# A change to a kernel

A Trainium2 kernel in raw Bass. Each change is traced through the code before it is run; then its result is given, and at the end why.

## The inputs

From the reference program:

~~~python
D_MODEL = 1024
BATCH = 1
SEQ = 256
DEPTH = 2
DEC_BATCH = 8
DEC_SEQ = 4
PAST_LEN = 2048
PAGE_SIZE = 128
N_META = 16
CONV_WIDTH = 31
D_CONV = D_MODEL
N_HEADS = D_MODEL // 64
QK_NOPE = 64
QK_ROPE = 32
V_HEAD = 64
KV_LORA = 4 * QK_NOPE
Q_LORA = D_MODEL // 2
ROPE_BASE = 10000.0
Q_BLOCK = 128
D_FF = 2816
N_EXPERTS = 8
TOP_K = 2
D_EXPERT = 7 * D_MODEL // 2
N_CONV_LAYERS = (DEPTH + 1) // 2
N_ATTN_LAYERS = DEPTH // 2
N_DENSE_LAYERS = (DEPTH + 1) // 2
N_MOE_LAYERS = DEPTH // 2
ALPHA = (2.0 * DEPTH) ** 0.25
BETA = (8.0 * DEPTH) ** -0.25
SM_SCALE = (QK_NOPE + QK_ROPE) ** -0.5
LN_EPS = 1e-5
RMS_EPS = 1e-6
kernel_name = 'conformer_mla_hybrid_decode_step'
~~~

The reference program's inputs, by name, type and shape:

~~~text
x_prompt: float32 [1, 256, 1024]
x_sample: float32 [8, 4, 1024]
state_conv: float32 [1, 8, 30, 1024]
cache_ckv: float32 [1, 160, 128, 256]
cache_krope: float32 [1, 160, 128, 32]
page_table: int32 [8, 16]
meta_tokens: float32 [16, 1024]
conv_w_in: float32 [1, 1024, 2048]
conv_b_in: float32 [1, 2048]
conv_w_dw: float32 [1, 31, 1024]
conv_b_dw: float32 [1, 1024]
conv_ln_g: float32 [1, 1024]
conv_ln_b: float32 [1, 1024]
conv_w_out: float32 [1, 1024, 1024]
mla_w_in: float32 [1, 1024, 800]
mla_g_q: float32 [1, 512]
mla_g_kv: float32 [1, 256]
mla_w_uq: float32 [1, 512, 16, 96]
mla_w_uk: float32 [1, 256, 16, 64]
mla_w_uv: float32 [1, 256, 16, 64]
mla_w_out: float32 [1, 16, 64, 1024]
ffn_w_gu: float32 [1, 1024, 5632]
ffn_w_down: float32 [1, 2816, 1024]
moe_w_router: float32 [1, 1024, 8]
moe_w_gu: float32 [1, 8, 1024, 7168]
moe_w_down: float32 [1, 8, 3584, 1024]
ln_g: float32 [2, 2, 1024]
ln_b: float32 [2, 2, 1024]
~~~

## The kernel

This version passes the check below. Parts that the changes do not touch are left out, as marked.

~~~python
from contextlib import ExitStack
import numpy as np
import concourse.bass as bass
from concourse import mybir
F32 = mybir.dt.float32
F32R = mybir.dt.float32r
I32 = mybir.dt.int32
ALU = mybir.AluOpType
ACT = mybir.ActivationFunctionType
AX = mybir.AxisListType.X
P = 128
D = 1024
DC = D // P
SEQ, N_META, DEC_B, DEC_T = 256, 16, 8, 4
# ... lines 15 to 18 left out
PAGES = PAST // PAGE
TAPS = 31
HIST = TAPS - 1
HEADS, NOPE, ROPE, VH = 16, 64, 32, 64
# ... lines 23 to 26 left out
NEXP, DEXP = 8, 3584
# ... lines 28 to 34 left out
TAIL = T - TAIL0
# ... lines 36 to 38 left out
SLOTS = P
MAX_JOBS = 12
WIDE = 1024
STEPS = -(-DEXP // WIDE)
HALVES = [min(WIDE, DEXP - WIDE * s) // 512 for s in range(STEPS)]
JOB_UNITS = 6 * sum(HALVES)
RAW, SPLIT = 6, 3
UNIT = 2048
AHEAD = 2
# ... lines 48 to 52 left out
U_MOUT = U_UQ + 4
U_MOE = U_MOUT + 4
# ... lines 55 to 61 left out
    def add(kind, s):
        first[kind, s] = len(order)
        order.extend((kind, s, part) for part in range(2 * HALVES[s]))
# ... lines 65 to 79 left out
NEXT_AFTER = last_unit("up", STEPS - 1)
HALF = SLOTS // 2
FIRST_JOBS = 3
# ... lines 83 to 89 stand in the diff
        for key in pattern:
            if left.get(key):
                seq.append(left[key].pop(0))
        assert not any(left.values())
    for h in range(2 * STEPS - 1):
        stages = {"g": ("gate", "H", h), "u": ("up", "H", h)}
        if h:
            stages["y"] = ("down",) + small[h - 1]
        add("gygyuyuy", stages)
        seq.append(("turn", "H", h, 0))
# ... lines 100 to 135 stand in the diff
assert VEC_ROWS <= P
def rope_tables():
    half = ROPE // 2
# ... lines 139 to 144 left out
def build(nc, x_prompt, x_sample, state_conv, cache_ckv, cache_krope, page_table, meta_tokens,
# ... lines 146 to 153 left out
    def place(name, off, shape, dt=F32):
        size = int(np.prod(shape[1:])) * 4
        assert base + off + size <= limit, (name, off, size)
        return nc.alloc_sbuf_tensor_at(name, shape, dt, offset=base + off)
    def sem(name):
        return ctx.enter_context(nc.semaphore(name))
    class Region:
        def __init__(self, start, end):
            self.at, self.end = start, end
        def __call__(self, name, shape, dt=F32):
            t = place(name, self.at, shape, dt)
            self.at += int(np.prod(shape[1:])) * 4
            self.at = -(-self.at // 32) * 32
            assert self.at <= self.end, (name, self.at, self.end)
            return t
    KB = 1024
    ACTV = T * DC * 4
# ... lines 171 to 177 stand in the diff
    x_lo = place("x_lo", A0 + 2 * ACTV, [P, DC, T], F32R)
    work = place("work", A0 + 3 * ACTV, [P, DC, T])
    sq = place("sq", A0 + 4 * ACTV, [P, DC, T])
    Z0 = A0 + 5 * ACTV
    LIM = limit - base
    cst = Region(Z0, LIM)
    ident = cst("ident", [P, P])
    ones = cst("ones", [P, P])
    before = cst("before", [P, P])
# ... lines 187 to 195 left out
    Z = cst.at
# ... lines 197 to 201 left out
    gate = cv("gate", [P, 2, T])
# ... lines 203 to 277 left out
    mo = Region(Z, LIM)
    xt = mo("xt", [P, 3, D])
# ... lines 280 to 304 left out
    jobi = mo("jobi", [P, MAX_JOBS + 2], I32)
    slot_i = mo("slot_i", [P, 2, 2, 3], I32)
    xt_hi = place("xt_hi", mo.at, [P, 3, D], F32R)
# ... lines 308 to 318 stand in the diff
    sg = me("sg", [P, WIDE])
    picks = place("picks", me.at, [P, 3, PLACES], F32R)
    hh = me("hh", [P, WIDE])
    xrow = me("xrow", [P, D])
    y_row = me("y_row", [P, D])
# ... lines 324 to 337 stand in the diff
    last_t = place("last_t", A0 + 5632, [P, 3, SLOTS])
    comb = place("comb", A0 + 7168, [P, 3 * P])
    zrow = place("zrow", A0 + 4 * ACTV + 1024, [P, D])
    y_tok = [xt[:, 0], xt[:, 1], xt[:, 2], half_p[:], sg_p[:], hh_p[:]]
    rows_in = nc.dram_tensor("rows_in", [(MAX_JOBS + 1) * SLOTS, D], F32, kind="Internal").ap()
    rows_out = nc.dram_tensor("rows_out", [(MAX_JOBS + 1) * SLOTS, D], F32, kind="Internal").ap()
    ps = ctx.enter_context(nc.psum_tensor("ps", [P, 8, 512], F32))
# ... lines 345 to 356 left out
    hist_turned = sem("hist_turned")
    hist_copied = sem("hist_copied")
    x_ld = sem("x_ld")
# ... lines 360 to 365 stand in the diff
    group_free = sem("group_free")
    gate_ready = sem("gate_ready")
    xpose = sem("xpose")
# ... lines 369 to 417 left out
    rt_act = sem("rt_act")
    rt_const = sem("rt_const")
# ... lines 420 to 428 stand in the diff
    y_st = sem("y_st")
    slots_ready = sem("slots_ready")
    rows_lo = sem("rows_lo")
    rows_sent = sem("rows_sent")
    rows_ld = sem("rows_ld")
# ... lines 434 to 456 left out
    def block_unit(u, w, kc0, nk, c0, n=256):
# ... lines 458 to 487 left out
    def raw_target(u):
        return 32 * (u // RAW + 1)
    def moe_slot_base(s):
        return 32 * len([u for u in range(U_MOE) if u % RAW == s])
# ... lines 492 to 498 stand in the diff
        if u == ROPE_U:
            o = out[:, 0:UNIT].rearrange("p (c a r b n) -> p c a r b n", c=8, a=2, r=4, b=2)
# ... lines 501 to 523 left out
    def tail_values(to, i):
        a, q = divmod(i, 2)
        rows = slice(VH * a, VH * a + VH)
# ... lines 527 to 529 left out
    def turned(s):
        if s < STEPS - 1:
# ... lines 532 to 560 stand in the diff
        return c + 4 if c < 3 else 2 * c + 2
    def windows(m):
        a = u_s[:, m]
        return bass.AP(tensor=a.tensor, offset=a.offset, ap=[a.ap[0], [HIST + DEC_T, DEC_B], [1, DEC_T], [1, TAPS]])
    def tap_row(m):
        return w_dw[:, m].unsqueeze(1).unsqueeze(1).broadcast_to([P, DEC_B, DEC_T, TAPS])
    def page_of(engine, s, p):
        at = slice(s * PAGES + p, s * PAGES + p + 1) if isinstance(s, int) else bass.ds(s * PAGES + p, 1)
        return engine.value_load(pages[0:1, at], min_val=0, max_val=cache_ckv.shape[1] - 1)
    @block.sync
    def _(sp):
        xt = [(xtok[0:N_META, 0], meta_tokens), (xtok[N_META:P, 0], x_prompt[0, 0:P - N_META]),
# ... lines 573 to 575 left out
        for o, i in xt:
            sp.dma_start(o, i).then_inc(x_ld, 16)
        def load(u):
            if u >= RAW:
                sp.wait_ge(lo_done, u - RAW + 1)
            for o, i in unit_loads(u):
                sp.dma_start(o, i).then_inc(raw_ready[u % RAW], 16)
        load(0)
        load(1)
        half = HIST * 4
# ... lines 586 to 617 left out
        sp.wait_ge(p_vc, PAIRS + 1)
        fetch(numbers, 1)
        with sp.Fori(1, DEC_B // 2) as it:
            for b in range(2):
                numbers = page_numbers(it * 2 + b)
                sp.wait_ge(s_pv, it * 2 + (b - 1))
                fetch(numbers, b)
        def gate_src(e):
            v = e_gu[bass.ds(e, 1)].rearrange("e p c n -> p (e c) n")
            def src(kind, s, part, half=False):
                n, nk = (512, 4) if half else (512 * HALVES[s], 4 // HALVES[s])
                c0 = (512 if half else WIDE) * s + (DEXP if kind == "up" else 0)
# ... lines 630 to 637 left out
        def fetch_unit(to, src, ready):
            sp.dma_start(to.rearrange("p (c n) -> p c n", n=512 if src.shape[-1] == 512 else WIDE), src).then_inc(ready, 16)
        sp.wait_ge(ranked, 1)
        gates, downs = {}, {}
        for i, x in enumerate("HAB"):
# ... lines 643 to 668 stand in the diff
        sp.dma_start(y_prompt[0, P - N_META:2 * P - N_META], acc[:, 1]).then_inc(stores, 16)
        sp.wait_ge(fin_out, 3)
        sp.dma_start(y_prompt[0, 2 * P - N_META:SEQ], acc[0:QT, 2]).then_inc(stores, 16)
        sp.dma_start(y_sample.rearrange("b t d -> (b t) d"), acc[QT:TAIL, 2]).then_inc(stores, 16)
    @block.gpsimd
    def _(pool):
        nc.gpsimd.memset(ident[:], 1.0).then_inc(consts_made, 1)
# ... lines 676 to 686 left out
        pool.wait_ge(unit_used, U_MIN)
# ... lines 688 to 734 left out
        pool.wait_ge(slots_ready, 1)
        for b, (t0, n) in enumerate(TB):
# ... lines 737 to 758 stand in the diff
                pool.indirect_dma_start(out=y_tok[2 * b + o][0:n], out_offset=None, in_=rows_out,
                                        in_offset=bass.IndirectOffsetOnAxis(ap=slot_i[0:n, 1, o, b:b + 1], axis=0)
                                        ).then_inc(y_back, 16)
    @block.scalar
    def _(act):
# ... lines 764 to 776 left out
        def split(u, it=None, late=False):
# ... lines 778 to 780 left out
            act.wait_ge(raw_ready[u % RAW], raw_target(u) + (0 if it is None else it * 32))
            if u >= SPLIT:
                act.wait_ge(unit_used, extra + (u - SPLIT + 1))
# ... lines 784 to 795 left out
        def clear_rows(i):
            if i == 0:
                act.wait_ge(zrow_made, 1)
            to = [rows_in[SLOTS * b:SLOTS * b + SLOTS] for b in range(MAX_JOBS + 1)]
# ... lines 800 to 922 left out
        for q, bank in enumerate(WUK_BANKS):
            last = nc.scalar.activation(wukT[:, 2 * q:2 * q + 2], ps[:, bank, :].rearrange("p (j r) -> p j r", j=2), ACT.Copy)
        last.then_inc(mla_act, 1)
        for q, bank in enumerate(K_BANKS):
# ... lines 927 to 982 left out
        for i in range(4):
            at, of = tail_values(x_hi, i)
# ... lines 985 to 994 left out
        for i in range(6):
# ... lines 996 to 999 left out
            nc.scalar.activation(xt[0:n, b, 512 * hf:512 * hf + 512], ps[0:n, ROW_BANKS[i], :], ACT.Copy).then_inc(rt_act, 1)
        act.wait_ge(rt_dve, 1)
        nc.scalar.activation(tk[:, 3], tk[:, 2], ACT.Exp).then_inc(rt_act, 1)
        def y_out(j):
            act.wait_ge(unit_used, j * JOB_UNITS + (FIRST_JOBS * JOB_UNITS + U_MOE))
            act.wait_ge(y_st, j * 16 + ZERO_STORES * 16)
            nc.scalar.activation(y_row[:], ps[:, 4:6, :].rearrange("p b n -> p (b n)"), ACT.Copy).then_inc(m_yc, 1)
            act.wait_ge(m_yc, j + 1)
            act.dma_start(rows_out[bass.ds(j * SLOTS + 5 * HALF, SLOTS)], y_row[:]).then_inc(y_st, 16)
        def rows_upper(n, bank):
            act.wait_ge(m_g, n)
            nc.scalar.activation(g_hi[:], ps[:, bank:bank + 2, :].rearrange("p b (c s) -> p (b c) s", s=SLOTS), ACT.Copy).then_inc(m_gh, 1)
        def split_moe(k, j):
            u = U_MOE + k
            act.wait_ge(raw_ready[u % RAW], moe_raw_target(RAW + k, j))
# ... lines 1015 to 1077 stand in the diff
                    split_moe(k + AHEAD, j)
                if k == 1:
                    y_out(j)
                if last and k == last_unit("gate", STEPS - 1) + 2:
                    nc.scalar.activation(lastw[:, 11, 0:1], eps[:, 0:1], ACT.Sqrt)
                if k - 1 in SILU_AFTER:
                    s = SILU_AFTER[k - 1]
                    act.wait_ge(unit_used, j * JOB_UNITS + (FIRST_JOBS * JOB_UNITS + U_MOE + k))
                    nc.scalar.activation(sg[:, 0:512 * HALVES[s]], ps[:, 0:HALVES[s], :].rearrange("p b n -> p (b n)"), ACT.Silu
                                         ).then_inc(m_sg, 1)
                if k - 1 in TURN_AFTER:
                    s = TURN_AFTER[k - 1]
                    act.wait_ge(m_hT, j * STEPS + (s + 1))
                    to, of = turned(s)
                    nc.scalar.activation(hT_hi[:, to], of, ACT.Copy).then_inc(m_hTc, 1)
                if k - 1 == NEXT_AFTER and not last:
                    rows_upper(j + 2, 6)
                if k - 1 == NEXT_AFTER and last:
                    act.wait_ge(last_pe, 1)
                    nc.scalar.activation(comb[:], ps[:, 6, 0:3 * P], ACT.Copy).then_inc(last_act, 1)
# ... lines 1098 to 1116 left out
    def _(v):
        V = nc.vector
# ... lines 1119 to 1548 left out
        key, rank_e, heavy, light, sign, over, more, plain, dyn, first_row, limit_, shift = [ex[:, i] for i in range(12)]
        square, by_first, tokens = [P, NEXP, NEXP], [P, FIRST_JOBS, NEXP], [P, 3, NEXP]
        chain(V.scalar_tensor_tensor(out=key, in0=counts, scalar=float(NEXP), in1=eidx[:], op0=ALU.mult, op1=ALU.subtract))
# ... lines 1552 to 1559 left out
        mark(V.scalar_tensor_tensor(out=over, in0=sign, scalar=-float(HALF), in1=counts, op0=ALU.mult, op1=ALU.add))
# ... lines 1561 to 1563 left out
        mark(V.scalar_tensor_tensor(out=first_row, in0=rank_e, scalar=-float(NEXP - 2), in1=light, op0=ALU.add, op1=ALU.mult))
        chain(V.tensor_scalar(limit_, sign, float(HALF), float(SLOTS), ALU.mult, ALU.add))
        mark(V.scalar_tensor_tensor(out=jobs[:], in0=over, scalar=float(SLOTS), in1=more, op0=ALU.is_gt, op1=ALU.add))
        mark(V.scalar_tensor_tensor(out=first_row, in0=heavy, scalar=2.0, in1=first_row, op0=ALU.mult, op1=ALU.add))
        chain(V.scalar_tensor_tensor(out=key, in0=plain, scalar=float(4 * T), in1=limit_, op0=ALU.mult, op1=ALU.add))
# ... lines 1569 to 1576 left out
        chain(V.scalar_tensor_tensor(out=first_row, in0=first_row, scalar=float(HALF), in1=dyn, op0=ALU.mult, op1=ALU.add))
# ... lines 1578 to 1590 left out
        def job_table():
# ... lines 1592 to 1597 left out
            V.tensor_copy(jobi[:], jobf[:]).then_inc(table_ready, 1)
# ... lines 1599 to 1606 left out
                            ).then_inc(m_gl, 1)
        def gathered_lower(c):
# ... lines 1609 to 1639 stand in the diff
                acc_start(k - 4)
            if k == 7:
                weights()
            if k == TABLE_AT:
                v.wait_ge(table_ready, 1)
# ... lines 1645 to 1677 stand in the diff
            chain(V.tensor_scalar(minus_row[:, 0:1], jobf[:, MAX_JOBS:MAX_JOBS + 1], -float(SLOTS), -float(5 * HALF), ALU.mult, ALU.add))
            chain(V.tensor_scalar(pick_no, tk[:, 6:8], minus_row[:, 0:1], float(SLOTS), ALU.add, ALU.add))
            mark(V.scalar_tensor_tensor(out=pick_w, in0=pick_no, scalar=0.0, in1=tk[:, 4:6], op0=ALU.is_ge, op1=ALU.mult))
# ... lines 1681 to 1695 left out
        def job(j, last=False):
            for k in range(JOB_UNITS):
# ... lines 1698 to 1716 left out
                if k - 1 in TURN_AFTER:
                    s = TURN_AFTER[k - 1]
                    v.wait_ge(m_hTc, j * STEPS + (s + 1))
                    to, of = turned(s)
# ... lines 1721 to 1756 left out
    def _(pe):
# ... lines 1758 to 2068 left out
        def page_scores(s, b, g):
# ... lines 2070 to 2073 left out
            nc.tensor.matmul(ps[:, bank, q0:q0 + 4 * NQ], kr4[:, g % 2], qsr[b][:].rearrange("p a q -> p (a q)"), start=True, stop=False,
                             skip_group_check=True)
            for p in range(4):
                out = ps[:, bank, q0 + NQ * p:q0 + NQ * p + NQ]
                for c in range(RC):
                    m = nc.tensor.matmul(out, kt[:, g % 2, p, P * c:P * c + P], qs[b][:, c], start=False, stop=c == RC - 1,
                                         skip_group_check=True)
# ... lines 2081 to 2097 left out
        def turn_outputs(s):
# ... lines 2099 to 2101 left out
            nc.tensor.matmul(ps[:, 5, 2 * NQ:3 * NQ], o_sb[:, LORA:LORA + 1].broadcast_to([P, P]), fold[:], start=True, stop=True,
                             skip_group_check=True).then_inc(s_fin, 1)
# ... lines 2104 to 2135 left out
        for h in range(HEADS):
            r0 = VH * (h % 2)
            bank, c0 = (h % 4) // 2 + 4 * (h % 2), TAIL * (h // 4)
# ... lines 2139 to 2171 left out
            m.then_inc(m_g, 1)
        def split_product(out, hi, lo, wh, wl, start, stop):
# ... lines 2174 to 2182 stand in the diff
            for b, (t0, n) in enumerate(TB):
                if c == 0:
                    pe.wait_ge(rt_dve, b + 2)
# ... lines 2186 to 2189 left out
            m.then_inc(f_gt, 1)
        def gather_lower(c):
            if c >= 3:
                pe.wait_ge(f_gl, c - 2)
# ... lines 2194 to 2198 left out
            m.then_inc(f_gt, 1)
        def gather(c):
            gather_upper(c)
            gather_lower(c)
        pe.wait_ge(rt_act, 1)
        idle(27, ROW_BANKS[0])
        pe.wait_ge(rt_act, 6)
        for c in range(3):
            gather_upper(c)
# ... lines 2208 to 2265 stand in the diff
            for k, (kind, s, part) in enumerate(ORDER):
                u = U_MOE + k
                n = HALVES[s]
                if k == 0:
                    pe.wait_ge(m_gl, j + 1)
                if kind == "gate" and part == 0 and s >= 1:
                    pe.wait_ge(m_sg, j * STEPS + s)
                if kind == "up" and part == 0 and s >= 1:
                    pe.wait_ge(m_h, j * STEPS + s)
                if kind == "down" and part == 0:
# ... lines 2276 to 2282 stand in the diff
                        hi, lo = hT_hi[:, (8 if s == STEPS - 1 else 0) + c], hT_lo[:, (8 if s == STEPS - 1 else 0) + c]
                        start, stop = s == 0 and c == 0, s == STEPS - 1 and c == 4 * n - 1
                    else:
# ... lines 2286 to 2288 left out
                    wh, wl = w_hi[:, u % SPLIT, 512 * i:512 * i + 512], w_lo[:, u % SPLIT, 512 * i:512 * i + 512]
# ... lines 2290 to 2293 left out
                        m.then_inc(last_pe, 1)
                m.then_inc(unit_used, 1)
                if k in TURN_AFTER:
# ... lines 2297 to 2303 stand in the diff
                    m.then_inc(m_hT, 1)
                if k == NEXT_AFTER:
                    pe.wait_ge(m_hTl, j * STEPS + (STEPS - 1))
                if k == NEXT_AFTER and not last:
                    pe.wait_ge(rows_ld, j * 16 + 32)
# ... lines 2309 to 2349 left out
~~~

## The check

Each version is built for the chip and then run in the instruction-level simulator with its race detector on. The run must end, and the outputs must be finite and agree with the reference within bounds. A version can fail by a data race, a semaphore race, a deadlock, NaN or inf, wrong values, a read of memory that it has not written, or a refusal by the build. The simulator fills memory that was never written with NaN and refuses most reads of bytes that still belong to an earlier tile.

## Change 1, to the kernel above

~~~diff
--- before.py
+++ after.py
@@ -83,7 +83,7 @@
 def wide(x, s):
     return 1 if x == "H" else HALVES[s]
 def first_jobs_schedule():
-    small = [(x, d) for d in range(STEPS) for x in "AB"]
+    small = [(x, d) for x in "AB" for d in range(STEPS)]
     seq = []
     def add(pattern, stages):
         left = {key: [stage + (part,) for part in range(2 * wide(*stage[1:]))] for key, stage in stages.items()}
@@ -100,36 +100,37 @@
         add("aaaadbbbbd", {"a": ("gate",) + small[h], "b": ("up",) + small[h], "d": ("down", "H", h)})
         seq.append(("turn",) + small[h] + (0,))
     x, d = small[-1]
-    add("aabbyy", {"a": ("gate", x, d), "b": ("up", x, d), "y": ("down", "A", d)})
+    add("aayybbyy", {"a": ("gate", x, d), "b": ("up", x, d), "y": ("down",) + small[-2]})
     seq += [("turn", x, d, 0), ("rows", x, d, 0)]
     add("yy", {"y": ("down", x, d)})
     return seq
 FIRST_SEQ = first_jobs_schedule()
 FIRST_UNITS = [unit for unit in FIRST_SEQ if unit[0] in ("gate", "up", "down")]
 assert len(FIRST_UNITS) == FIRST_JOBS * JOB_UNITS
-GATES, UPS, DOWNS, TURNS, DOWN_N, TURN_N = {}, {}, {}, {}, {}, {}
+GATES, UPS, DOWNS, TURNS = {}, {}, {}, {}
+TURN_N, TURNED_BEFORE = {}, {}
 at_unit = 0
 for kind_, x_, s_, part_ in FIRST_SEQ:
     if kind_ in ("gate", "up", "down"):
+        TURNED_BEFORE[at_unit] = (len([q for q in TURN_N if q[0] == "H"]), len([q for q in TURN_N if q[0] != "H"]))
         at_unit += 1
         if part_ == 2 * wide(x_, s_) - 1:
             {"gate": GATES, "up": UPS, "down": DOWNS}[kind_][at_unit - 1] = (x_, s_)
-        if kind_ == "down" and part_ == 0:
-            DOWN_N[x_, s_] = len(DOWN_N)
     if kind_ == "turn":
         TURNS[at_unit - 1] = (x_, s_)
-        TURN_N[x_, s_] = len(TURN_N)
+        TURN_N[x_, s_] = len([q for q in TURN_N if (q[0] == "H") == (x_ == "H")])
     if kind_ == "rows":
         ROWS_AFTER = at_unit - 1
+SMALL_N = {key: i for i, key in enumerate(q for q in GATES.values() if q[0] != "H")}
+SPLIT_NO = {k: i for i, k in enumerate(k for k, unit in enumerate(FIRST_UNITS) if unit[1] == "H")}
+SPLIT_FIRST = len(SPLIT_NO)
 SWITCH = len(FIRST_UNITS) - RAW
-F_RAW, F_HI = 5, 4
+F_RAW, F_SPLIT = 8, 2
 TABLE_AT = 8
-HI_SWITCH = SWITCH - RAW
 PLACES = 5 * HALF
-assert SWITCH % RAW == 0 and JOB_UNITS % RAW == 0
-PACKED = {"H": 0, "A": 1, "B": 2}
-LAST_DOWN = {"H": DOWN_N["H", 2 * STEPS - 2], "A": DOWN_N["A", STEPS - 1], "B": DOWN_N["B", STEPS - 1]}
-assert len(DOWN_N) == len(TURN_N) == len(GATES) == len(UPS)
+FLUSHED = {"A": 0, "H": 1, "B": 2}
+assert SWITCH % F_RAW == 0 and JOB_UNITS % RAW == 0 and SPLIT_FIRST % F_SPLIT == 0
+assert sorted(FLUSHED, key=lambda x: max(k for k, unit in DOWNS.items() if unit[0] == x)) == ["A", "H", "B"]
 VEC_N = [2 * DC, 4 * DC, 4 * DC, DC, DC, DC, QLORA // P, RC]
 VEC_AT = [(sum(VEC_N[:i]), n) for i, n in enumerate(VEC_N)]
 VEC_ROWS = sum(VEC_N)
@@ -171,7 +172,7 @@
     raw = place("raw", 0, [P, RAW, UNIT])
     w_hi = place("w_hi", 48 * KB, [P, SPLIT, UNIT], F32R)
     w_lo = place("w_lo", 72 * KB, [P, SPLIT, UNIT], F32R)
-    f_hi = place("f_hi", 8 * F_RAW * KB, [P, F_HI, UNIT], F32R)
+    raw_more = [place("raw6", 64 * KB, [P, UNIT]), place("raw7", 88 * KB, [P, UNIT])]
     A0 = 96 * KB
     xres = place("xres", A0, [P, DC, T])
     x_hi = place("x_hi", A0 + ACTV, [P, DC, T], F32R)
@@ -308,11 +309,11 @@
     hT_hi = mo("hT_hi", [P, 12, SLOTS], F32R)
     hT_lo = mo("hT_lo", [P, 12, SLOTS], F32R)
     half_p = mo("half_p", [P, WIDE])
-    fold_p = mo("fold_p", [P, HALF])
     xt_lo = place("xt_lo", mo.at, [P, 3, D], F32R)
     sg_p = mo("sg_p", [P, WIDE])
     hh_p = mo("hh_p", [P, WIDE])
-    hT_w = mo("hT_w", [P, 8, SLOTS], F32R)
+    hT_s = mo("hT_s", [P, 4, SLOTS])
+    hT_x = mo("hT_x", [P, 2, SLOTS])
     me = Region(A0 + ACTV, Z0)
     g_hi = me("g_hi", [P, DC, SLOTS], F32R)
     g_lo = me("g_lo", [P, DC, SLOTS], F32R)
@@ -324,14 +325,17 @@
     gbc = me("gbc", [P, D])
     bbc = me("bbc", [P, D])
     sqt = place("sqt", A0, [P, D])
-    g3 = place("g3", A0 + ACTV + 24 * KB, [P, 3, DC, SLOTS], F32R)
-    g_p = [g3[:, 2], g3[:, 0], g3[:, 1]]
+    gx = Region(A0 + ACTV + 24 * KB, Z0)
+    g3 = gx("g3", [P, 3, DC, HALF], F32R)
+    g_s = place("g_s", A0 + ACTV + 24 * KB, [P, 3, DC, HALF])
+    sgx = gx("sgx", [P, 256])
+    hhx = gx("hhx", [P, 256])
     place_no = sg[:, 0:PLACES]
     lgT = sg[0:NEXP, 512:512 + T]
     GATHER_HI, GATHER_LO = (4, 6, 2), (5, 7, 3)
     COMB_BANKS = (0, 2, 6)
     ADD_AFTER = {12: (0,), 19: (1,), 25: (2,), JOB_UNITS - 2: (3, 4, 5)}
-    y_p = [xt[:, i] for i in range(3)]
+    y_s = {x: xt[:, i, 0:512] for i, x in enumerate("ABH")}
     stat = place("stat", A0 + 4 * KB, [P, 3, 4])
     lastw = place("lastw", A0 + 4352, [P, 12, 3])
     slot_no = place("slot_no", A0 + 4608, [P, SLOTS])
@@ -360,6 +364,7 @@
     hist_ld = sem("hist_ld")
     consts_made = sem("consts_made")
     raw_ready = [sem(f"raw_ready{i}") for i in range(RAW)]
+    raw_more_ready = [sem(f"raw_ready{i}") for i in range(RAW, F_RAW)]
     hi_done = sem("hi_done")
     lo_done = sem("lo_done")
     unit_used = sem("unit_used")
@@ -420,9 +425,9 @@
     table_ready = sem("table_ready")
     m_g, m_gh, m_gl, m_sg, m_h, m_hT, m_hTc, m_hTl, m_yc = [
         sem("mo_" + n) for n in ("rows_turned", "g_hi", "g_lo", "silu", "h", "h_t", "hT_hi", "hT_lo", "y_copied")]
-    f_gt, f_gh, f_gl, f_sm, f_tg, f_gs, f_sp, f_hm, f_hp, f_t, f_th, f_tl, f_fl, f_fc, f_fd = [
-        sem("first_" + n) for n in ("rows_turned", "g_hi", "g_lo", "silu", "half_gate", "gate_sum", "silu_p", "h", "h_p",
-                                    "h_t", "hT_hi", "hT_lo", "flushed", "half_y", "y_sum")]
+    f_gt, f_gh, f_gl, f_sm, f_sp, f_hm, f_hp, f_t, f_th, f_tl, f_ts, f_fl = [
+        sem("first_" + n) for n in ("rows_turned", "g_hi", "g_lo", "silu", "silu_s", "h", "h_s",
+                                    "h_t", "hT_hi", "hT_lo", "hT_s", "flushed")]
     ranked = sem("ranked")
     f_st = sem("first_stored")
     zrow_made = sem("zrow_made")
@@ -492,7 +497,7 @@
     def moe_raw_target(k, j):
         u = U_MOE + k
         first = (u % RAW - U_MOE) % RAW
-        in_first = 16 * SWITCH // F_RAW if u % RAW < F_RAW else 0
+        in_first = 16 * SWITCH // F_RAW
         return moe_slot_base(u % RAW) + in_first + 16 * ((k - first) // RAW + 1) + j * (16 * JOB_UNITS // RAW)
     ROPE_U = U_MIN + 3
     def split_copies(u, out, src):
@@ -532,29 +537,26 @@
             return slice(0, 8), ps[:, 6:8, :].rearrange("p b (c s) -> p (b c) s", s=SLOTS)
         return slice(8, 12), ps[:, 0, :].rearrange("p (c s) -> p c s", s=SLOTS)
     def raw_place(k):
-        return (k + F_RAW - 1) % F_RAW if k < SWITCH else (U_MOE + k) % RAW
-    def hi_place(k):
-        return k % F_HI if k < HI_SWITCH else (U_MOE + k) % SPLIT + F_HI - SPLIT
-    def used_before(place_, k):
-        return max([q + 1 for q in range(k) if place_(q) == place_(k)] + [0])
+        return k % F_RAW if k < SWITCH else (U_MOE + k) % RAW
+    def last_in_place(k):
+        return max([q for q in range(k) if raw_place(q) == raw_place(k)], default=None)
     def first_raw(k):
-        return raw[:, raw_place(k)]
+        i = raw_place(k)
+        return raw[:, i] if i < RAW else raw_more[i - RAW][:]
+    def first_ready(k):
+        i = raw_place(k)
+        return raw_ready[i] if i < RAW else raw_more_ready[i - RAW]
     def first_raw_wait(engine, k):
-        engine.wait_ge(raw_ready[raw_place(k)], moe_slot_base(raw_place(k)) + 16 * (k // F_RAW + 1) if k < SWITCH else
-                       moe_raw_target(k - SWITCH, 0))
-    def first_hi(k):
-        return f_hi[:, hi_place(k)]
-    def packed(buf, x, s):
-        return buf[:, 0:512 * wide(x, s)].rearrange("p (b n) -> p b n", n=512)
-    def gate_rows(x, s, rows):
-        return ps[rows, 1:2, :] if x == "H" else ps[rows, 0:wide(x, s), :]
-    def up_rows(x, s, rows):
-        return ps[rows, 3:4, :] if x == "H" else ps[rows, 2:2 + wide(x, s), :]
-    def packed_turned(x, s):
-        if x == "H":
-            return hT_hi[:, 4:8], ps[:, 3, 0:4 * HALF].rearrange("p (c s) -> p c s", s=HALF)
-        n = 4 * wide(x, s)
-        return hT_w[:, 0:n], ps[:, 2, 0:n * HALF].rearrange("p (c s) -> p c s", s=HALF)
+        i = raw_place(k)
+        if k >= SWITCH:
+            engine.wait_ge(first_ready(k), moe_raw_target(k - SWITCH, 0))
+        else:
+            engine.wait_ge(first_ready(k), (moe_slot_base(i) if i < RAW else 0) + 16 * (k // F_RAW + 1))
+    def wait_place_free(engine, k):
+        q = last_in_place(k)
+        engine.wait_ge(unit_used, U_MOE + (0 if q is None else q + 1))
+    def narrow(s):
+        return 256 * wide("A", s)
     def turned_upper_rows(c):
         return c + 1 if c < 3 else 2 * c + 1
     def turned_lower_rows(c):
@@ -643,26 +645,32 @@
             e = sp.value_load(first_i[0:1, i:i + 1], min_val=0, max_val=NEXP - 1)
             gates[x], downs[x] = gate_src(e), down_src(e)
         for k, (kind, x, s, part) in enumerate(FIRST_UNITS):
-            sp.wait_ge(lo_done, U_MOE + used_before(raw_place, k))
-            if raw_place(k) == F_RAW:
-                sp.wait_ge(unit_used, U_MOE + max(q for q in range(HI_SWITCH) if hi_place(q) == 0) + 1)
-            fetch_unit(first_raw(k), downs[x](s, part, x == "H") if kind == "down" else gates[x](kind, s, part, x == "H"),
-                       raw_ready[raw_place(k)])
-            if k == RAW + 2:
+            if k == 0:
+                sp.wait_ge(lo_done, U_MOE)
+            if k >= RAW:
+                wait_place_free(sp, k)
+            fetch_unit(first_raw(k), downs[x](s, part, x == "H") if kind == "down" else gates[x](kind, s, part, x == "H"), first_ready(k))
+            if k == RAW + 4:
                 sp.wait_ge(rows_sent, 6 * 16)
                 sp.dma_start(xrow[:], rows_in[5 * HALF:7 * HALF]).then_inc(rows_ld, 16)
         sp.wait_ge(table_ready, 1)
         n_jobs = sp.value_load(jobi[0:1, MAX_JOBS:MAX_JOBS + 1], min_val=NEXP - FIRST_JOBS, max_val=MAX_JOBS - FIRST_JOBS)
-        with sp.Fori(0, n_jobs) as j:
-            e = sp.value_load(jobi[0:1, bass.ds(j, 1)], min_val=0, max_val=NEXP - 1)
+        def fetch_job(j, at, next_rows, after_first=False):
+            e = sp.value_load(jobi[0:1, at], min_val=0, max_val=NEXP - 1)
             gate, down = gate_src(e), down_src(e)
             for k, (kind, s, part) in enumerate(ORDER):
                 u = U_MOE + k
-                sp.wait_ge(lo_done, j * JOB_UNITS + (FIRST_JOBS * JOB_UNITS + u - RAW + 1))
+                if after_first and k < RAW:
+                    wait_place_free(sp, len(FIRST_UNITS) + k)
+                else:
+                    sp.wait_ge(lo_done, j * JOB_UNITS + (SPLIT_FIRST + u - RAW + 1))
                 fetch_unit(slot(u, UNIT), down(s, part) if kind == "down" else gate(kind, s, part), raw_ready[u % RAW])
                 if k == RAW + 2:
                     sp.wait_ge(m_g, j + 1)
-                    sp.dma_start(xrow[:], rows_in[bass.ds(j * SLOTS + 7 * HALF, SLOTS)]).then_inc(rows_ld, 16)
+                    sp.dma_start(xrow[:], rows_in[next_rows]).then_inc(rows_ld, 16)
+        fetch_job(0, slice(0, 1), slice(7 * HALF, 7 * HALF + SLOTS), after_first=True)
+        with sp.Fori(1, n_jobs) as j:
+            fetch_job(j, bass.ds(j, 1), bass.ds(j * SLOTS + 7 * HALF, SLOTS))
         sp.wait_ge(fin_out, 1)
         sp.dma_start(y_prompt[0, 0:P - N_META], acc[N_META:P, 0]).then_inc(stores, 16)
         sp.wait_ge(fin_out, 2)
@@ -737,22 +745,14 @@
             for o in range(2):
                 pool.indirect_dma_start(out=rows_in, out_offset=bass.IndirectOffsetOnAxis(ap=slot_i[0:n, 0, o, b:b + 1], axis=0),
                                         in_=xt[0:n, b], in_offset=None).then_inc(rows_sent, 16)
-        pool.wait_ge(f_fl, len(DOWN_N))
-        halves = list(zip("HAB", (half_p, sg_p, hh_p)))
-        for x, to in halves:
-            pool.dma_start(to[0:HALF], y_p[PACKED[x]][HALF:P]).then_inc(f_fc, 16)
-        for i, (x, half) in enumerate(halves):
-            pool.wait_ge(unit_used, U_MOE + FIRST_JOBS * JOB_UNITS + 10 * i + 10)
-            pool.wait_ge(f_fc, FIRST_JOBS * 16)
-            y = y_p[PACKED[x]][0:HALF]
-            nc.gpsimd.tensor_tensor(y, y, half[0:HALF], ALU.add).then_inc(f_fd, 1)
-        for i, (x, half) in enumerate(halves):
-            pool.wait_ge(f_fd, i + 1)
-            r0 = SLOTS + HALF * (PACKED[x] + 2) % (3 * HALF)
-            pool.dma_start(rows_out[r0:r0 + HALF], y_p[PACKED[x]][0:HALF]).then_inc(f_st, 16)
+        for x in FLUSHED:
+            pool.wait_ge(f_fl, FLUSHED[x] + 1)
+            r0 = SLOTS + HALF * "ABH".index(x)
+            for a in range(2):
+                pool.dma_start(rows_out[r0:r0 + HALF, 512 * a:512 * a + 512], y_s[x][HALF * a:HALF * a + HALF]).then_inc(f_st, 16)
         nc.gpsimd.iota(slot_no[:], pattern=[[1, SLOTS]], base=0, channel_multiplier=0,
                        allow_small_or_imprecise_dtypes=True).then_inc(slot_made, 1)
-        pool.wait_ge(f_st, FIRST_JOBS * 16)
+        pool.wait_ge(f_st, 2 * FIRST_JOBS * 16)
         pool.wait_ge(last_dve, 3 + 1)
         for b, (t0, n) in enumerate(TB):
             for o in range(2):
@@ -1015,63 +1015,63 @@
             act.wait_ge(unit_used, j * JOB_UNITS + (FIRST_JOBS * JOB_UNITS + u - SPLIT + 1))
             nc.scalar.activation(w_hi[:, u % SPLIT], raw[:, u % RAW], ACT.Copy).then_inc(hi_done, 1)
         def split_first(k):
-            if k >= len(FIRST_UNITS):
-                split_moe(k - len(FIRST_UNITS), 0)
-                return
+            n = SPLIT_NO[k]
             first_raw_wait(act, k)
-            act.wait_ge(unit_used, U_MOE + used_before(hi_place, k))
-            nc.scalar.activation(first_hi(k), first_raw(k), ACT.Copy).then_inc(hi_done, 1)
+            act.wait_ge(unit_used, U_MOE + max([q + 1 for q in SPLIT_NO if SPLIT_NO[q] == n - F_SPLIT], default=0))
+            nc.scalar.activation(w_hi[:, n % F_SPLIT], first_raw(k), ACT.Copy).then_inc(hi_done, 1)
         def gathered_upper(c):
             act.wait_ge(f_gt, turned_upper_rows(c))
             of = ps[:, GATHER_HI[c % 3]]
             nc.scalar.activation(g_hi[:, c], of[:, 3 * HALF:PLACES], ACT.Copy)
-            nc.scalar.activation(g3[:, :, c, 0:HALF], of[:, 0:3 * HALF].rearrange("p (x n) -> p x n", x=3), ACT.Copy).then_inc(f_gh, 1)
-        def turned_upper(x, s):
-            act.wait_ge(f_t, TURN_N[x, s] + 1)
-            if x == "H":
-                nc.scalar.activation(hT_hi[:, 0:4], ps[:, 2, :].rearrange("p (c s) -> p c s", s=SLOTS), ACT.Copy)
-            to, of = packed_turned(x, s)
-            nc.scalar.activation(to[:, :, 0:HALF], of, ACT.Copy).then_inc(f_th, 1)
+            nc.scalar.activation(g3[:, :, c], of[:, 0:3 * HALF].rearrange("p (x n) -> p x n", x=3), ACT.Copy).then_inc(f_gh, 1)
         act.wait_ge(lo_done, U_MOE)
         split_first(0)
         for c in range(DC):
             gathered_upper(c)
             if c == 3:
                 split_first(1)
-        split_first(2)
         for k in range(len(FIRST_UNITS) + 1):
             e = k - 1
             if k == TABLE_AT:
                 act.wait_ge(table_ready, 1)
                 n_jobs = act.value_load(jobi[0:1, MAX_JOBS:MAX_JOBS + 1], min_val=NEXP - FIRST_JOBS, max_val=MAX_JOBS - FIRST_JOBS)
                 last_job = act.value_load(jobi[0:1, MAX_JOBS + 1:MAX_JOBS + 2], min_val=NEXP - FIRST_JOBS - 1, max_val=MAX_JOBS - FIRST_JOBS - 1)
-            if e in DOWNS and DOWNS[e][1] == 0:
+            if e == ROWS_AFTER:
+                x, s = TURNS[e]
+                act.wait_ge(f_t, len(TURNS))
+                nc.scalar.activation(hT_s[:, 0:narrow(s) // P], ps[:, 2, 0:narrow(s)].rearrange("p (c s) -> p c s", s=SLOTS), ACT.Copy
+                                     ).then_inc(f_ts, 1)
+                rows_upper(1, 0)
+            if e in GATES:
+                x, s = GATES[e]
+                act.wait_ge(unit_used, U_MOE + e + 1)
+                if x == "H":
+                    nc.scalar.activation(sg[:, 0:512], ps[:, 0, :], ACT.Silu)
+                    nc.scalar.activation(sgx[:], ps[:, 1, 0:256], ACT.Silu).then_inc(f_sm, 1)
+                else:
+                    nc.scalar.activation(sg_p[:, 0:narrow(s)], ps[:, 0, 0:narrow(s)], ACT.Silu).then_inc(f_sp, 1)
+            if e in DOWNS and DOWNS[e] in (("A", STEPS - 1), ("B", STEPS - 1)):
                 x, s = DOWNS[e]
                 act.wait_ge(rows_sent, 6 * 16)
                 act.wait_ge(rt_dve, 5)
                 act.wait_ge(unit_used, U_MOE + e + 1)
-                nc.scalar.activation(y_p[PACKED[x]], ps[:, 6:8, :].rearrange("p b n -> p (b n)"), ACT.Copy).then_inc(f_fl, 1)
-            if e == ROWS_AFTER:
-                turned_upper(*TURNS[e])
-                rows_upper(1, 0)
-            if e in GATES:
-                x, s = GATES[e]
+                nc.scalar.activation(y_s[x], ps[:, 7, :], ACT.Copy).then_inc(f_fl, 1)
+            if e in DOWNS and DOWNS[e] == ("H", 2 * STEPS - 2):
                 act.wait_ge(unit_used, U_MOE + e + 1)
-                nc.scalar.activation(packed(half_p[0:HALF], x, s), gate_rows(x, s, slice(HALF, P)), ACT.Copy).then_inc(f_tg, 1)
+                nc.scalar.activation(y_s["H"], ps[:, 6, :], ACT.Copy).then_inc(f_fl, 1)
+            if k + 3 in SPLIT_NO and SPLIT_NO[k + 3] >= 2:
+                split_first(k + 3)
+            if len(FIRST_UNITS) <= k + AHEAD < len(FIRST_UNITS) + AHEAD:
+                split_moe(k + AHEAD - len(FIRST_UNITS), 0)
+            if e in TURNS and e != ROWS_AFTER:
+                x, s = TURNS[e]
+                act.wait_ge(f_t, len([q for q in TURNS if q <= e]))
                 if x == "H":
-                    nc.scalar.activation(sg[:, 0:512], ps[:, 0, :], ACT.Silu).then_inc(f_sm, 1)
-            if e - 1 in GATES:
-                x, s = GATES[e - 1]
-                n = 512 * wide(x, s)
-                act.wait_ge(f_gs, len([q for q in GATES if q < e]))
-                nc.scalar.activation(sg_p[HALF:P, 0:n], sg_p[0:HALF, 0:n], ACT.Silu)
-                nc.scalar.activation(sg_p[0:HALF, 0:n], sg_p[0:HALF, 0:n], ACT.Silu).then_inc(f_sp, 1)
-            if k + F_HI - 1 < HI_SWITCH:
-                split_first(k + F_HI - 1)
-            elif HI_SWITCH <= k + AHEAD < len(FIRST_UNITS) + AHEAD:
-                split_first(k + AHEAD)
-            if e in TURNS and e != ROWS_AFTER:
-                turned_upper(*TURNS[e])
+                    nc.scalar.activation(hT_hi[:, 0:4], ps[:, 2, :].rearrange("p (c s) -> p c s", s=SLOTS), ACT.Copy)
+                    nc.scalar.activation(hT_x[:], ps[:, 3, 0:256].rearrange("p (c s) -> p c s", s=SLOTS), ACT.Copy).then_inc(f_th, 1)
+                else:
+                    nc.scalar.activation(hT_s[:, 0:narrow(s) // P], ps[:, 2, 0:narrow(s)].rearrange("p (c s) -> p c s", s=SLOTS), ACT.Copy
+                                         ).then_inc(f_ts, 1)
         def job(j, last=False):
             for k in range(JOB_UNITS):
                 if not last or k + AHEAD < JOB_UNITS:
@@ -1609,31 +1609,22 @@
             v.wait_ge(f_gt, turned_lower_rows(c))
             of = ps[:, GATHER_LO[c % 3]]
             V.tensor_copy(g_lo[:, c], of[:, 3 * HALF:PLACES])
-            V.tensor_copy(g3[:, :, c, HALF:P], of[:, 0:3 * HALF].rearrange("p (x n) -> p x n", x=3)).then_inc(f_gl, 1)
+            v.wait_ge(f_gh, c + 1)
+            V.tensor_tensor(g_s[:, :, c], of[:, 0:3 * HALF].rearrange("p (x n) -> p x n", x=3), g_s[:, :, c], ALU.add).then_inc(f_gl, 1)
         def split_moe(k, j):
             u = U_MOE + k
-            v.wait_ge(hi_done, j * JOB_UNITS + (FIRST_JOBS * JOB_UNITS + u + 1))
+            v.wait_ge(hi_done, j * JOB_UNITS + (SPLIT_FIRST + u + 1))
             V.tensor_tensor(w_lo[:, u % SPLIT], raw[:, u % RAW], w_hi[:, u % SPLIT].bitcast(F32), ALU.subtract).then_inc(lo_done, 1)
         def split_first(k):
-            if k >= len(FIRST_UNITS):
-                split_moe(k - len(FIRST_UNITS), 0)
-                return
-            v.wait_ge(hi_done, U_MOE + k + 1)
-            v.wait_ge(unit_used, U_MOE + max(k - SPLIT + 1, 0))
-            V.tensor_tensor(w_lo[:, (U_MOE + k) % SPLIT], first_raw(k), first_hi(k).bitcast(F32), ALU.subtract).then_inc(lo_done, 1)
+            n = SPLIT_NO[k]
+            v.wait_ge(hi_done, U_MOE + n + 1)
+            V.tensor_tensor(w_lo[:, n % F_SPLIT], first_raw(k), w_hi[:, n % F_SPLIT].bitcast(F32), ALU.subtract).then_inc(lo_done, 1)
         split_first(0)
-        V.tensor_tensor(fold_p[:], ident[:, 0:HALF], ident[:, HALF:P], ALU.add)
         for c in range(DC):
             gathered_lower(c)
             if c == 3:
                 split_first(1)
                 job_table()
-        def turned_lower(x, s):
-            v.wait_ge(f_th, TURN_N[x, s] + 1)
-            if x == "H":
-                V.tensor_tensor(hT_lo[:, 0:4], ps[:, 2, :].rearrange("p (c s) -> p c s", s=SLOTS), hT_hi[:, 0:4].bitcast(F32), ALU.subtract)
-            to, of = packed_turned(x, s)
-            V.tensor_tensor(to[:, :, HALF:P], of, to[:, :, 0:HALF].bitcast(F32), ALU.subtract).then_inc(f_tl, 1)
         for k in range(len(FIRST_UNITS) + 1):
             e = k - 1
             if 4 <= k < 7:
@@ -1645,33 +1636,25 @@
                 n_jobs = v.value_load(jobi[0:1, MAX_JOBS:MAX_JOBS + 1], min_val=NEXP - FIRST_JOBS, max_val=MAX_JOBS - FIRST_JOBS)
                 last_job = v.value_load(jobi[0:1, MAX_JOBS + 1:MAX_JOBS + 2], min_val=NEXP - FIRST_JOBS - 1, max_val=MAX_JOBS - FIRST_JOBS - 1)
             if e == ROWS_AFTER:
-                turned_lower(*TURNS[e])
-            if e in DOWNS and DOWNS[e][1]:
-                x, s = DOWNS[e]
-                v.wait_ge(unit_used, U_MOE + e + 1)
-                v.wait_ge(f_fl, DOWN_N[x, s])
-                y = y_p[PACKED[x]]
-                V.tensor_tensor(y, y, ps[:, 6:8, :].rearrange("p b n -> p (b n)"), ALU.add).then_inc(f_fl, 1)
-            if e == ROWS_AFTER:
                 rows_lower(1, 0)
             if e in UPS:
                 x, s = UPS[e]
-                n_up = len([q for q in UPS if q <= e])
                 v.wait_ge(unit_used, U_MOE + e + 1)
                 if x == "H":
                     v.wait_ge(f_sm, s + 1)
-                    V.tensor_tensor(hh[:, 0:512], sg[:, 0:512], ps[:, 2, :], ALU.mult).then_inc(f_hm, 1)
-                v.wait_ge(f_sp, n_up)
-                V.tensor_tensor(packed(hh_p, x, s), packed(sg_p, x, s), up_rows(x, s, slice(0, P)), ALU.mult).then_inc(f_hp, 1)
-            if e in GATES:
-                x, s = GATES[e]
-                v.wait_ge(f_tg, len([q for q in GATES if q <= e]))
-                V.tensor_tensor(packed(sg_p[0:HALF], x, s), gate_rows(x, s, slice(0, HALF)), packed(half_p[0:HALF], x, s), ALU.add
-                                ).then_inc(f_gs, 1)
-            if k < len(FIRST_UNITS):
+                    V.tensor_tensor(hh[:, 0:512], sg[:, 0:512], ps[:, 2, :], ALU.mult)
+                    V.tensor_tensor(hhx[:], sgx[:], ps[:, 3, 0:256], ALU.mult).then_inc(f_hm, 1)
+                else:
+                    v.wait_ge(f_sp, SMALL_N[x, s] + 1)
+                    V.tensor_tensor(hh_p[:, 0:narrow(s)], sg_p[:, 0:narrow(s)], ps[:, 2, 0:narrow(s)], ALU.mult).then_inc(f_hp, 1)
+            if k + AHEAD in SPLIT_NO and SPLIT_NO[k + AHEAD] >= 2:
                 split_first(k + AHEAD)
-            if e in TURNS and e != ROWS_AFTER:
-                turned_lower(*TURNS[e])
+            if len(FIRST_UNITS) <= k + AHEAD < len(FIRST_UNITS) + AHEAD:
+                split_moe(k + AHEAD - len(FIRST_UNITS), 0)
+            if e in TURNS and TURNS[e][0] == "H":
+                v.wait_ge(f_th, TURN_N[TURNS[e]] + 1)
+                V.tensor_tensor(hT_lo[:, 0:4], ps[:, 2, :].rearrange("p (c s) -> p c s", s=SLOTS), hT_hi[:, 0:4].bitcast(F32), ALU.subtract
+                                ).then_inc(f_tl, 1)
         minus_row, pick_no, pick_w, first_w, rows_f = [lastw[:, 0], lastw[:, 1:3], lastw[:, 3:5], lastw[:, 5:7], lastw[:, 7:9]]
         slot_of, slot_w = lastw[:, 9], lastw[:, 10]
         def last_places():
@@ -2174,9 +2157,10 @@
             nc.tensor.matmul(out, hi, wh, start=start, stop=False, skip_group_check=True)
             nc.tensor.matmul(out, hi, wl, start=False, stop=False, skip_group_check=True)
             return nc.tensor.matmul(out, lo, wh, start=False, stop=stop, skip_group_check=True)
-        def packed_product(out, both, wh, wl, start, stop):
-            nc.tensor.matmul(out, both, wh, start=start, stop=False, skip_group_check=True)
-            return nc.tensor.matmul(out, both, wl, start=False, stop=stop, skip_group_check=True)
+        def plain_pair(out, x, w, start, stop):
+            for a in range(2):
+                m = nc.tensor.matmul(out(a), x, w(a), start=start, stop=stop, skip_group_check=True)
+            return m
         def gather_upper(c):
             if c >= 3:
                 pe.wait_ge(f_gh, c - 2)
@@ -2208,58 +2192,89 @@
         for c in range(3):
             gather_lower(c)
         gather(3)
-        k = 0
+        def half_rows(bank, n):
+            return lambda a: ps[HALF * a:HALF * a + HALF, bank, 0:n]
+        def columns(w, c0, n):
+            return lambda a: w[:, c0 + n * a:c0 + n * a + n]
+        def turn_first(x, s):
+            if x == "H":
+                pe.wait_ge(f_hm, s + 1)
+                for c in range(4):
+                    nc.tensor.transpose(ps[:, 2, P * c:P * c + P], hh[:, P * c:P * c + P], ident[:])
+                for c in range(2):
+                    m = nc.tensor.transpose(ps[:, 3, P * c:P * c + P], hhx[:, P * c:P * c + P], ident[:])
+            else:
+                pe.wait_ge(f_hp, SMALL_N[x, s] + 1)
+                for c in range(narrow(s) // P):
+                    m = nc.tensor.transpose(ps[:, 2, P * c:P * c + P], hh_p[:, P * c:P * c + P], ident[:])
+            m.then_inc(f_t, 1)
+        def large_unit(k, kind, s, part):
+            w = first_raw(k)
+            first_raw_wait(pe, k)
+            for q in range(2 if kind == "down" else 4):
+                if kind == "down":
+                    c = 2 * part + q
+                    at = HALF * (c // 2)
+                    plain_pair(half_rows(6, 512), hT_x[:, c % 2, at:at + HALF], columns(w, WIDE * q, 512),
+                               s == 0 and c == 0, s == 2 * STEPS - 2 and c == 3)
+                else:
+                    c = 4 * part + q
+                    if kind == "gate" and s == 0:
+                        pe.wait_ge(f_gl, c + 1)
+                    plain_pair(half_rows(1 if kind == "gate" else 3, 256), g_s[:, 2, c], columns(w, 512 * q, 256), c == 0, c == DC - 1)
+            pe.wait_ge(lo_done, U_MOE + SPLIT_NO[k] + 1)
+            for i in range(4):
+                at = slice(512 * i, 512 * i + 512)
+                wh, wl = w_hi[:, SPLIT_NO[k] % F_SPLIT, at], w_lo[:, SPLIT_NO[k] % F_SPLIT, at]
+                if kind == "down":
+                    c = 2 * part + i // 2
+                    m = split_product(ps[:, 4 + i % 2, :], hT_hi[:, c], hT_lo[:, c], wh, wl, s == 0 and c == 0, s == 2 * STEPS - 2 and c == 3)
+                else:
+                    c = 4 * part + i
+                    m = split_product(ps[:, 0 if kind == "gate" else 2, :], g_hi[:, c], g_lo[:, c], wh, wl, c == 0, c == DC - 1)
+            return m
+        def small_unit(k, kind, x, s, part):
+            w, n = first_raw(k), wide(x, s)
+            if kind == "down":
+                for q in range(2):
+                    c = 2 * part + q
+                    at = HALF * (c // (2 * n))
+                    m = plain_pair(half_rows(7, 512), hT_s[:, c % (2 * n), at:at + HALF], columns(w, WIDE * q, 512),
+                                   s == 0 and c == 0, s == STEPS - 1 and c == 4 * n - 1)
+            else:
+                for q in range(4 // n):
+                    c = (4 // n) * part + q
+                    m = plain_pair(half_rows(0 if kind == "gate" else 2, 256 * n), g_s[:, "AB".index(x), c], columns(w, 512 * n * q, 256 * n),
+                                   c == 0, c == DC - 1)
+            return m
         k = 0
         for kind, x, s, part in FIRST_SEQ:
-            n = wide(x, s)
             if kind == "turn":
-                if x == "H":
-                    pe.wait_ge(f_hm, s + 1)
-                    for c in range(4):
-                        nc.tensor.transpose(ps[:, 2, P * c:P * c + P], hh[:, P * c:P * c + P], ident[:])
-                pe.wait_ge(f_hp, TURN_N[x, s] + 1)
-                for c in range(4 * n):
-                    m = nc.tensor.matmul(ps[:, 3 if x == "H" else 2, HALF * c:HALF * c + HALF], hh_p[:, P * c:P * c + P], fold_p[:],
-                                         start=True, stop=True, skip_group_check=True)
-                m.then_inc(f_t, 1)
+                turn_first(x, s)
                 continue
             if kind == "rows":
                 pe.wait_ge(rows_ld, 16)
                 turn_rows(0)
                 continue
-            if kind == "gate" and x == "H" and s == 0:
-                if part == 1:
-                    for c in range(4, DC):
-                        gather(c)
-            if kind == "up":
-                pe.wait_ge(f_tl, len([q for q in TURNS if q < k]))
-            if kind == "down":
-                pe.wait_ge(f_tl, TURN_N[x, s] + 1)
-                pe.wait_ge(f_fl, DOWN_N[x, s])
+            if kind == "gate" and x == "H" and s == 0 and part == 1:
+                for c in range(4, DC):
+                    gather(c)
+            if kind == "up" and part == 0 and k in TURNED_BEFORE:
+                pe.wait_ge(f_tl, TURNED_BEFORE[k][0])
+                pe.wait_ge(f_ts, TURNED_BEFORE[k][1])
+            if kind == "down" and part == 0:
+                pe.wait_ge(f_tl if x == "H" else f_ts, TURN_N[x, s] + 1)
+            if kind == "down" and part == 0 and x == "B" and s == 0:
+                pe.wait_ge(f_fl, FLUSHED["A"] + 1)
             if k == TABLE_AT:
                 pe.wait_ge(table_ready, 1)
                 n_jobs = pe.value_load(jobi[0:1, MAX_JOBS:MAX_JOBS + 1], min_val=NEXP - FIRST_JOBS, max_val=MAX_JOBS - FIRST_JOBS)
                 last_job = pe.value_load(jobi[0:1, MAX_JOBS + 1:MAX_JOBS + 2], min_val=NEXP - FIRST_JOBS - 1, max_val=MAX_JOBS - FIRST_JOBS - 1)
-            u = U_MOE + k
-            pe.wait_ge(lo_done, u + 1)
-            for i in range(4):
-                wh, wl = first_hi(k)[:, 512 * i:512 * i + 512], w_lo[:, u % SPLIT, 512 * i:512 * i + 512]
-                if kind == "down":
-                    c = 2 * part + i // 2
-                    if x == "H":
-                        split_product(ps[:, 4 + i % 2, :], hT_hi[:, c], hT_lo[:, c], wh, wl,
-                                      s == 0 and c == 0, s == 2 * STEPS - 2 and c == 3)
-                    h = hT_hi[:, 4 + c] if x == "H" else hT_w[:, c]
-                    m = packed_product(ps[:, 6 + i % 2, :], h, wh, wl, c == 0, c == 4 * n - 1)
-                else:
-                    c = (4 // n) * part + i // n
-                    at = 0 if kind == "gate" else 2
-                    if kind == "gate" and x == "H" and s == 0:
-                        pe.wait_ge(f_gh, c + 1)
-                        pe.wait_ge(f_gl, c + 1)
-                    if x == "H":
-                        split_product(ps[:, at, :], g_hi[:, c], g_lo[:, c], wh, wl, c == 0, c == DC - 1)
-                    m = packed_product(ps[:, at + (1 if x == "H" else i % n), :], g_p[PACKED[x]][:, c], wh, wl, c == 0, c == DC - 1)
+            if x == "H":
+                m = large_unit(k, kind, s, part)
+            else:
+                first_raw_wait(pe, k)
+                m = small_unit(k, kind, x, s, part)
             m.then_inc(unit_used, 1)
             k += 1
         def job(j, last=False):
@@ -2276,7 +2291,7 @@
                     pe.wait_ge(m_hTl, j * STEPS + (s + 1))
                     if s == 0:
                         pe.wait_ge(m_yc, j + 1)
-                pe.wait_ge(lo_done, j * JOB_UNITS + (FIRST_JOBS * JOB_UNITS + u + 1))
+                pe.wait_ge(lo_done, j * JOB_UNITS + (SPLIT_FIRST + u + 1))
                 for i in range(4):
                     if kind == "down":
                         bank, c = 4 + i % 2, 2 * part + i // 2
@@ -2297,7 +2312,7 @@
                     t = TURN_AFTER[k]
                     pe.wait_ge(m_h, j * STEPS + (t + 1))
                     if t == 0:
-                        pe.wait_ge(f_fl, len(DOWN_N))
+                        pe.wait_ge(f_fl, len(FLUSHED))
                     bank = 6 if t < STEPS - 1 else 0
                     for c in range(4 * HALVES[t]):
                         m = nc.tensor.transpose(ps[:, bank + c // 4, P * (c % 4):P * (c % 4) + P], hh[:, P * c:P * c + P], ident[:])
~~~

### Trace

1. Diff, in order.
   - Schedule: all A stages precede B. The tail pattern becomes "aayybbyy". `TURN_N` is counted per kind, and `SPLIT_NO`, `SPLIT_FIRST`, `F_RAW, F_SPLIT = 8, 2` and `FLUSHED` are new.
   - Memory: `f_hi`, `fold_p` and `hT_w` go. `raw6` (64 KB), `raw7` (88 KB), `hT_s`, `hT_x`, `sgx`, `hhx` and a smaller `g3` aliased by `g_s` arrive.
   - Semaphores: `raw_more_ready` and `f_ts` are added; `f_tg`, `f_gs`, `f_fc` and `f_fd` are removed.
   - Sync: places are freed by `unit_used`, and job 0 is peeled from the loop.
   - GpSimd: six half stores, two per `f_fl` wait; `f_st` waits for 96.
   - Scalar and Vector: only H units are split; Silu, turns and flushes are rewritten.
   - PE: `plain_pair` uses fp32 on half rows; down uses banks 6 (H) and 7 (A, B).

2. Counts. `HALVES` = [2,2,2,1], so `JOB_UNITS` is 42 and there are 126 first units. H has 7 stages of 6 units, so `SPLIT_FIRST` = 42. `SWITCH` = 120, divisible by 8. Stage h=0 gives g0 g1 u0 u1 as units 0 to 3 (there is no "y"), then "aaaadbbbbd" gives A gates 4..7, H down 8, A ups 9..12, H down 13.

3. Do `raw6` and `raw7` collide with splits? They lie on `w_hi[2]` and `w_lo[2]`, while first splits use `n % F_SPLIT`, slots 0 and 1. Unit 6 waits `unit_used >= U_MOE`, so earlier products are finished. The last uses are units 118 and 119. `split_moe(0, 0)` waits for `U_MOE + 124`, which is later. Closed.

4. Raw targets. Slots 0..5 each receive 120/8 = 15 fetches before the switch, 240 counts, equal to `in_first`. Unit 120+k lands in (U_MOE+k)%6, since 120 is a multiple of 6. Job 0 unit k waits for unit 120+k, a small unit read only by PE. Closed.

5. PSUM and half rows. For n=2, `columns(w, 1024*q, 512)` fills partitions 0..63 and 64..127 of bank 0. These are different quadrants, so each half's start clears only its own bits, as the Trainium skill's PSUM page states for the zero region. Chunk c of the turned result is `hT_s[:, c % 4]` at column 64*(c//4), matching. Bank 7 is flushed for A before B's first down through `f_fl >= 1`. Bank 2 is protected by `f_tl` and `f_ts` before each up. Closed.

6. `g_s` over `g3`: each takes 3*8*64*4 = 6144 bytes at the same address. Vector waits `f_gh >= c + 1`, adds one PSUM and one SBUF operand, then increments `f_gl`. PE waits `f_gl >= c + 1`. `sgx` and `hhx` end at 32 KB past `me`'s start, inside the old `g3`. Closed on order.

7. Stores: r0 is SLOTS + 0, 64, 128 for A, B, H, as the old modulo gave. Six stores of 16 make 96. The last downs end in the order A, H, B, matching `FLUSHED`. Closed.

8. Is each H unit split once by Scalar? The prologue runs `split_first(0)` and, at c == 3, `split_first(1)`. The line `split_first(2)` is removed. The loop starts at k=0 with `if k + 3 in SPLIT_NO and SPLIT_NO[k + 3] >= 2`. At k=0 that is unit 3, with n=3. Unit 2 would need k=-1. Unit 2 is H up part 0, n=2, so no Scalar instruction ever splits it.

9. Vector's side: `k + AHEAD in SPLIT_NO` at k=0 gives unit 2. It waits `hi_done >= U_MOE + 3`. Scalar's increments are unit 0 (U_MOE+1), unit 1 (U_MOE+2) and unit 3 (U_MOE+3). The wait is thus met by the split of unit 3, and Vector reads `w_hi[0]`, still holding unit 0, together with `raw[:, 2]`.

10. Is that read of `raw[:, 2]` ordered after its fetch? Vector has no raw wait of its own. Scalar waited on slots 0, 1 and 3, not 2. The Trainium skill's DMA page says that completions are not FIFO per issuing engine. Neither Vector nor Scalar has a printed wait on unit 2's fetch itself before this read. PE's own `first_raw_wait(pe, 2)` does not cover Vector. This is a possible race; in time the fetch is probably long finished.

11. Continue the counts. PE unit 2 needs `lo_done >= U_MOE + 3`, which Vector supplies. PE unit 3 needs `U_MOE + 4`. Vector at k=1 runs `split_first(3)`, which waits `hi_done >= U_MOE + 4`. The value is U_MOE+3.

12. Who gives the fourth increment? Scalar at k=1..4 looks at units 4..7, all A gates and absent from `SPLIT_NO`. Its next split is unit 8 at k=5. Before that, k=2 serves the H gate (e=1), which needs only U_MOE+2 and passes. At k=4, e=3 is in `TURNS`, so Scalar executes `act.wait_ge(f_t, 1)`.

13. Can `f_t` reach 1? PE's `turn_first("H", 0)` follows unit 3 in program order and waits `f_hm >= 1`. Vector raises `f_hm` at e=3 after `unit_used >= U_MOE + 4`, which needs PE unit 3, which needs `lo_done >= U_MOE + 4`, which needs Vector's split 3, which needs Scalar's next split, which stands behind `f_t >= 1`. The cycle Scalar, PE, Vector, Scalar is closed. Vector is in fact already stopped at k=1. No other printed line in this phase increments `hi_done`. Even without the turn wait, the total would end at 41 instead of 42.

14. Weighing. The stall in steps 11 to 13 occurs on every schedule and needs no unseen line. The fetch without a wait of its own in step 10 is met slightly earlier, but is harmful only if unit 2's fetch is late; whether the detector takes the later fetch on the same queue as covering it is open. Wrong values cannot be reached, because the run does not end. The forecast is a hang in the first expert units, with a reported data race on `raw[:, 2]` as the main alternative.

Verdict before the run: it deadlocks (chance of passing: 3 in 100).

### Result

The version read memory that it had not written, or went out of bounds.

~~~text
RuntimeError: Attempt to read data for sbuf tensor g_s_186 (id: 143) accessed memory that's potentially conflicting with
  - g3_185 (line 158, 
~~~

## Trying a fix

The message refuses a read of g_s_186 over bytes that belong to g3_185; its line 158 is the return of `place`, after the first hunk's added line, and the message is cut there. Scalar writes `g3[:, :, c]`, increments `f_gh`, and Vector then reads `g_s[:, :, c]` as its second addend. `g_s` is a second tensor placed at `A0 + ACTV + 24 * KB` and has not written those bytes yet. Order is sound; ownership is not. The added `place("g_s", ...)` line sets it off. One tensor with a float32 view serves all uses without changing owners midway. Steps 8 to 13 also hold: unit 2 is never split by Scalar, because `split_first(2)` was removed while the loop starts at unit 3. That call must return.

~~~diff
--- before.py
+++ after.py
@@ -328,5 +328,5 @@
     gx = Region(A0 + ACTV + 24 * KB, Z0)
     g3 = gx("g3", [P, 3, DC, HALF], F32R)
-    g_s = place("g_s", A0 + ACTV + 24 * KB, [P, 3, DC, HALF])
+    g_s = g3[:].bitcast(F32)
     sgx = gx("sgx", [P, 256])
     hhx = gx("hhx", [P, 256])
@@ -1031,4 +1031,5 @@
             if c == 3:
                 split_first(1)
+        split_first(2)
         for k in range(len(FIRST_UNITS) + 1):
             e = k - 1
~~~

The partial sum is now read, added to and multiplied through the tensor that owns the bytes, so the refusal should go. Scalar splits unit 2 after the gathers; its wait for unit 0 is met, since the later gathers follow unit 0 on TensorE. `hi_done` and `lo_done` then reach 42 first splits. The remaining risks are the view's indexing as a four-dimensional access pattern and a later race or alias in the rewritten schedule. Chance of passing: 69 in 100.

The patched version passed the check.

The run confirms that the refusal is gone; the patched version was not run on a chip. The `g_s` hunk only quiets the check: addresses, order and Scalar's F32R write are unchanged. The other hunk would cure a hang, but no run tested either alone. Neither gives up a part of the change. Two corrections: the line added ahead of `place` is in the second hunk (`-100,36 +100,37`), not the first, and "That call must return" is too strong, since the unit loop could split unit 2.

## Why change 1 failed

The rule is the check's own: most reads through one tensor of bytes last written through another tensor placed over them are refused. Before the change Scalar and Vector wrote separate halves of `g3`, and every access used that tensor.

For this fault only the checker objects. The code gives both names the same addresses and layout, and `f_gh` sits on the writing activation, so a chip would read the bytes just written (not run).

The second fault, the missing split of unit 2, is real on any schedule: a wait for a count can be met only if enough increments are issued without any of them standing behind what depends on that wait.

The trace in hindsight. Step 6 went wrong where it ended "Closed on order". It assumed that equal addresses and a semaphore suffice, and did not ask through which tensor the bytes were written before the first read. The printed lines answer it: of the two tensors, `gathered_upper` writes only `g3`, and Vector's add both reads and first writes `g_s`.

The missing split in steps 8 to 13 recounts correctly, but no run showed that hang, because the gather loop comes first. The patched version restores the split of unit 2, which also settles the possible race in step 10, since Scalar waits for that fetch. Step 14 ranked these two first although the `g_s` read precedes them.

To carry over. When a change places a second tensor over a buffer, match every first read through it to a write made through that same tensor or a view of it, separately from addresses and semaphores. Then rank faults by program position: here the gather loop runs before the unit loop that would hang.
